# A change to a kernel

A Trainium2 kernel in raw Bass. Each change is traced through the code before it is run; then its result is given, and at the end why.

## The inputs

From the reference program:

~~~python
D_MODEL = 1024
BATCH = 1
SEQ = 256
DEPTH = 2
DEC_BATCH = 8
DEC_SEQ = 1
PAST_LEN = 2048
PAGE_SIZE = 128
N_EVEN = (DEPTH + 1) // 2
N_ODD = DEPTH // 2
MIX_A = D_MODEL // 2
MIX_B = D_MODEL - MIX_A
HG_HEAD_DIM = 128
HG_HEADS = MIX_A // HG_HEAD_DIM
GDN_HEAD_DIM = 128
GDN_HEADS = MIX_B // GDN_HEAD_DIM
GDN_CONV = 4
POOL_WINDOWS = (2, 4, 8, 16)
POOL_GROUPS = len(POOL_WINDOWS)
POOL_GROUP_DIM = D_MODEL // POOL_GROUPS
POOL_BUF = max(POOL_WINDOWS) - 1
D_FF = ((8 * D_MODEL // 3 + 127) // 128) * 128
IN_EVEN = 4 * MIX_A + 4 * MIX_B + 2 * GDN_HEADS
HG_CHUNK = 32
GDN_CHUNK = 64
EPS = 1e-6
kernel_name = 'hybrid_hgrn2_gdn_pool_decoder_step'
~~~

The reference program's inputs, by name, type and shape:

~~~text
x_prompt: float32 [1, 256, 1024]
x_sample: float32 [8, 1, 1024]
state_hgrn: float32 [1, 8, 4, 128, 128]
state_gdn: float32 [1, 8, 4, 128, 128]
state_gdn_conv: float32 [1, 8, 3, 1536]
state_pool: float32 [1, 8, 15, 1024]
hgrn_lb: float32 [1, 512]
w_in_even: float32 [1, 1024, 4104]
hgrn_norm_w: float32 [1, 128]
gdn_conv_w: float32 [1, 4, 1536]
gdn_a_log: float32 [1, 4]
gdn_dt_bias: float32 [1, 4]
gdn_norm_w: float32 [1, 128]
w_out_even: float32 [1, 1024, 1024]
pool_w_in: float32 [1, 1024, 1024]
pool_w_group: float32 [1, 4, 256, 256]
pool_scale: float32 [1, 1024]
norm_ffn1: float32 [2, 1024]
ffn1_w_gate: float32 [2, 1024, 2816]
ffn1_w_up: float32 [2, 1024, 2816]
ffn1_w_down: float32 [2, 2816, 1024]
norm_mix: float32 [2, 1024]
norm_ffn2: float32 [2, 1024]
ffn2_w_gate: float32 [2, 1024, 2816]
ffn2_w_up: float32 [2, 1024, 2816]
ffn2_w_down: float32 [2, 2816, 1024]
final_norm: float32 [1024]
~~~

## The kernel

This version passes the check below. Parts that the changes do not touch are left out, as marked.

~~~python
from contextlib import ExitStack
import numpy as np
import concourse.bass as bass
from concourse import mybir
F32 = mybir.dt.float32
F32R = mybir.dt.float32r
BF16 = mybir.dt.bfloat16
U16 = mybir.dt.uint16
ALU = mybir.AluOpType
ACT = mybir.ActivationFunctionType
P = 128
EPS = 1e-6
PROMPT, NSAMP = 256, 8
TOK = PROMPT + NSAMP
CH = PROMPT // P
D, DFF = 1024, 2816
KD, KF = D // P, DFF // P
BLK = 256
NB = DFF // BLK
# ... lines 20 to 24 left out
PBUF = max(WINDOWS) - 1
PAD = PBUF + 1
LEVELS = 7
# ... lines 28 to 33 stand in the diff
S_FFN = [0, FFN_SLOTS + 40, 2 * FFN_SLOTS + 40, 3 * FFN_SLOTS + 50]
S_PROJ = FFN_SLOTS
S_WOUT = S_PROJ + 32
S_PIN = 3 * FFN_SLOTS + 40
S_PGRP = S_PIN + 8
TOTAL = 4 * FFN_SLOTS + 50
assert S_PGRP + 2 == S_FFN[3] and S_FFN[3] + FFN_SLOTS == TOTAL
C_NORM, C_SCALE, C_CONV, C_HGN, C_GDN, NPAR = 0, 56, 64, 112, 113, 114
def build(nc, A, O_):
# ... lines 43 to 48 left out
    FFN_NORM = [0, 2, 3, 5]
    ctx = ExitStack()
    with ctx:
        def sb(name, shape, dt=F32, on=None):
            return (on or ctx).enter_context(nc.sbuf_tensor(name, shape, dt))
# ... lines 54 to 59 left out
        hn = sb("hn", [P, KD, TOK])
        rstd = sb("rstd", [P, TOK])
        ident = sb("ident", [P, P])
        mean_w = sb("mean_w", [P, P])
# ... lines 64 to 67 left out
        par = sb("par", [P, NPAR])
        HM = sb("HM", [P, P])
        eps = sb("eps", [P, 1])
        WAB = sb("WAB", [P, KD, 8])
        SEL = sb("SEL", [P, 4, NSAMP])
        ab8 = sb("ab8", [8, 8])
        with ExitStack() as ffn_space:
            x_hi = sb("x_hi", [P, KD, TOK], F32R, ffn_space)
            x_lo = sb("x_lo", [P, KD, TOK], F32R, ffn_space)
            a_hi = sb("a_hi", [P, KF, TOK], F32R, ffn_space)
            a_lo = sb("a_lo", [P, KF, TOK], F32R, ffn_space)
            sg = sb("sg", [P, 2, TOK], on=ffn_space)
            pr = sb("pr", [P, 2, TOK], on=ffn_space)
        XH = sb("XH", [P, KD * TOK])
        XL = sb("XL", [P, KD * TOK])
        HS1, HS2, TOTS = XL[:, 0:512], XL[:, 512:1024], XL[:, 1024:2048]
        PT = sb("PT", [P, 32, TOK])
        C = sb("C", [P, CT, TOK])
# ... lines 86 to 91 stand in the diff
        CROW = TU[:, :, :].rearrange("p i n -> p (i n)")[:, 0:CT * P]
        XVK = sb("XVK", [P, 24, P])
        X = XVK[:, 0:8, :]
# ... lines 95 to 100 left out
        PTf = PT[:, :, :].rearrange("p a b -> p (a b)")
        QP, KS = PTf[:, 16 * TOK:16 * TOK + 1024], PTf[:, 16 * TOK + 1024:16 * TOK + 2048]
        ATT = PTf[:, 16 * TOK + 2048:16 * TOK + 3072].rearrange("p (i n) -> p i n", n=P)
        HVT = PTf[:, 0:1024].rearrange("p (i n) -> p i n", n=P)
        HKT = PTf[:, 1024:2048].rearrange("p (i n) -> p i n", n=P)
# ... lines 106 to 119 left out
        KVH = sb("KVH", [P, 2, 32], F32R)
# ... lines 121 to 132 left out
        ps = ctx.enter_context(nc.psum_tensor("ps", [P, 8, 512], F32))
# ... lines 134 to 136 left out
        psB = ps[:, 6:8, :].rearrange("p b (i n) -> p (b i) n", n=P)
        psAf, psCf = [ps[:, b:b + 2, :].rearrange("p b n -> p (b n)") for b in (4, 0)]
# ... lines 139 to 149 stand in the diff
            if name not in stage_sem:
# ... lines 151 to 156 stand in the diff
            for r in bufs:
                eng.wait_ge(st(f"samp_out{r}"), 32 if r < 2 else 16)
# ... lines 159 to 165 left out
        def _(sp):
            def load(s, src, i=None):
                if s >= RAW:
                    sp.wait_ge(lo_done, v(s - RAW + 1, i, 8))
                sp.dma_start(raw[:, s % RAW, :], src).then_inc(raw_in[s % RAW], 16)
            def cols(w, half, c0):
                return w[half * 512:(half + 1) * 512, :].rearrange("(k p) n -> p k n", p=P)[:, :, bass.ds(c0, BLK)]
            def load4(s, src, i=None):
                if s >= RAW:
                    sp.wait_ge(lo_done, v(s - RAW + 1, i, 8))
                sp.dma_start(raw[:, s % RAW, :].rearrange("p (k n) -> p k n", k=4), src)\
                    .then_inc(raw_in[s % RAW], 16)
            def ffn(n):
                s0 = S_FFN[n]
# ... lines 180 to 182 left out
                with sp.Fori(0, NB // 2) as i:
                    for q in range(8):
                        c0 = i * (2 * BLK) + (1 + q // 4) * BLK
                        load4(s0 + 4 + q, cols((wg, wu)[q // 2 % 2], q % 2, c0), i)
                s1 = s0 + 4 * NB
# ... lines 188 to 193 left out
            for n, b in enumerate(PROJ):
                for half in range(2):
                    load4(S_PROJ + 2 * n + half, cols(w_in[0], half, b * BLK))
            for q, (n, half) in enumerate(WO):
                load4(S_WOUT + q, cols(w_out[0], half, n * BLK))
            ffn(1)
            ffn(2)
            for q in range(8):
                load4(S_PIN + q, cols(pool_in[0], q % 2, q // 2 * BLK))
# ... lines 203 to 226 stand in the diff
            act.wait_ge(st("gb_u"), 1)
            A.activation(GB[:, 6, :], GB[:, 7, :], ACT.Sigmoid).then_inc(st("beta"), 1)
            link(A.activation(GB[:, 1, :], GB[:, 0, :], ACT.Abs))
            link(A.activation(GB[:, 3, :], GB[:, 1, :], ACT.Exp, scale=-1.0))
            A.activation(ab8[:, 2:3], ab8[:, 1:2], ACT.Exp)
            A.activation(GB[:, 4, :], GB[:, 3, :], ACT.Ln, bias=1.0).then_inc(st("gb_ln"), 1)
# ... lines 233 to 237 left out
            A.activation(C[:, 0:8, :], C[:, 0:8, :], ACT.Silu).then_inc(st("conv_silu"), 1)
            slots(14, 15)
            act.wait_ge(st("conv_silu"), 1)
            A.activation(hn[:, :, :], C[:, 0:8, :], ACT.Square).then_inc(st("norm_sq"), 1)
            slots(15, 16)
            act.wait_ge(st("tok_T"), 1)
            A.copy(SMALL[:, 0:32], ps[:, 6, 0:32]).then_inc(st("gb_tok"), 1)
            act.wait_ge(st("conv"), 2)
            A.activation(C[:, 8:12, :], C[:, 8:12, :], ACT.Silu).then_inc(st("conv_silu"), 1)
            act.wait_ge(st("gb_rows_mm"), 1)
            A.activation(SMALL[:, 96:128], ps[:, 7, 0:32], ACT.Exp)
            A.copy(SMALL[:, 128:160], ps[:, 7, 32:64]).then_inc(st("bs"), 1)
# ... lines 250 to 254 left out
            A.activation(SMALL[:, 48:56], SMALL[:, 40:48], ACT.Exp, scale=-1.0).then_inc(st("ebt"), 1)
# ... lines 256 to 258 left out
            A.activation(RN[:, 0:TOK], ps[0:8, 7, 0:TOK], ACT.Sqrt, bias=eps[0:8, 0:1]).then_inc(st("norm_root"), 1)
# ... lines 260 to 271 left out
            act.wait_ge(p_ready, 10)
# ... lines 273 to 283 left out
            A.activation(SMALL[:, 224:256].rearrange("p (h b) -> p h b", h=4), qa[:, :, PROMPT:TOK],
                         ACT.Silu).then_inc(st("hg_in"), 1)
            slots(28, 29)
            act.wait_ge(st("vt_T"), 1)
            A.copy(VT[:, :, :], psB).then_inc(st("vt"), 1)
# ... lines 289 to 291 left out
            A.copy(KVH[:, 1, :], WV[:, 0, :]).then_inc(st("kv_hi"), 1)
            slots(31, 32)
            evac(15)
            act.wait_ge(p_ready, 16)
            act.wait_ge(st("hvt_T"), 1)
            act.wait_ge(st("hg_in"), 1)
            A.copy(HVT, psC).then_inc(st("hvt"), 1)
            gates = [lambda: A.activation(PT[:, 12:16, :], PT[:, 12:16, :], ACT.Sigmoid),
                     lambda: A.activation(PT[:, 28:32, :], PT[:, 28:32, :], ACT.Silu).then_inc(st("gates"), 1)]
            for l in range(1, LEVELS):
# ... lines 302 to 304 left out
                A.copy(half_cols(Xf, l, 0), half_cols(psAf, l, 0)).then_inc(st("inv_xc"), 1)
# ... lines 306 to 317 left out
                if l < LEVELS - 1:
                    act.wait_ge(st("inv_u"), l)
                    A.copy(U[:, :, :], psC).then_inc(st("inv"), 1)
# ... lines 321 to 323 left out
            A.copy(HKT, psC).then_inc(st("hkt"), 1)
            act.wait_ge(st("hs1_mm"), 1)
            A.copy(HS1, ps[:, 2, :]).then_inc(st("hs1"), 1)
            act.wait_ge(st("s1_mm"), 1)
            A.copy(S1[:, :, :], psA[:, 0:4, :]).then_inc(st("s1"), 1)
            act.wait_ge(st("ho_mm"), 1)
            samples_stored(act, (2, 3))
            A.copy(O[:, 0:4, 0:PROMPT], psC.rearrange("p (h c) t -> p h (c t)", h=4)).then_inc(st("o_a"), 1)
# ... lines 332 to 334 left out
            A.activation(hn[:, 0:4, :], O[:, 0:4, :], ACT.Square).then_inc(st("norm_sq"), 1)
            act.wait_ge(st("norm_ss"), 2)
            act.wait_ge(st("qk_n"), 2)
            A.activation(RN[0:4, :], ps[0:4, 0, 0:TOK], ACT.Sqrt, bias=eps[0:4, 0:1]).then_inc(st("norm_root"), 1)
            act.wait_ge(st("o_mm"), 1)
            A.copy(O[:, 4:8, 0:P], psA[:, 0:4, :])
            A.copy(O[:, 4:8, P:2 * P], psA[:, 4:8, :]).then_inc(st("o_b"), 1)
            act.wait_ge(st("o_b"), 1)
            A.activation(hn[:, 4:8, :], O[:, 4:8, :], ACT.Square).then_inc(st("norm_sq"), 1)
            act.wait_ge(st("norm_ss"), 3)
            A.activation(RN2[:, :], ps[0:4, 6, 0:TOK], ACT.Sqrt, bias=eps[0:4, 0:1]).then_inc(st("norm_root"), 1)
            samples_stored(act, (4, 5))
            for k in range(KD):
                if k % 4 == 0:
                    act.wait_ge(st("o_norm"), 2 * (k // 4) + 2)
# ... lines 350 to 366 stand in the diff
            act.wait_ge(st("prow_T"), 1)
            nc.scalar.copy(C[0:23, 0:4, 0:256], ps[0:23, 4:6, :].rearrange("p b (i n) -> p (b i) n", n=256))\
                .then_inc(st("prow"), 1)
            tick(S_PGRP)
            tick(S_PGRP + 1)
            norm(5)
        @block.scalar
        def _(act):
# ... lines 375 to 379 left out
            def tick(s, i=None):
                w = s + LEAD
                if w >= TOTAL:
                    return
                if w >= SPL:
                    act.wait_ge(used, v(w - SPL + 1, i, 8))
                act.wait_ge(raw_in[w % RAW], v(16 * (w // RAW + 1), i, 16 * 8 // RAW))
                nc.scalar.copy(w_hi[:, w % SPL, :], raw[:, w % RAW, :]).then_inc(hi_done, 1)
# ... lines 388 to 411 stand in the diff
                    nc.scalar.copy(a_hi[:, bass.ds(f, 2), :], pr[:, :, :]).then_inc(ahi_done, 1)
                def blk(b, i=None):
                    s = s0 + 4 * (b - b0)
# ... lines 415 to 420 stand in the diff
                    tick(s + 3, i)
                blk(b0)
                with act.Fori(0, NB // 2) as i:
                    blk(b0 + 1, i)
                    blk(b0 + 2, i)
                s1 = s0 + 4 * NB
                tick(s1)
                round_a(b0 + NB - 1)
# ... lines 429 to 435 left out
                norm(FFN_NORM[n] + 1)
                tick(s1 + KF - 1)
            act.wait_ge(x_T, 1)
            nc.scalar.copy(par[:, :], ps[:, 0, 0:NPAR]).then_inc(st("par_ok"), 1)
            for s in range(-LEAD, 0):
                tick(s)
# ... lines 442 to 461 stand in the diff
                    tick(S_PROJ + q)
            def conv(c0, n):
                dve.wait_ge(st("tap0"), n)
                for j in range(CONV - 2, -1, -1):
                    back = CONV - 1 - j
                    for c in range(c0, c0 + 4):
                        w = C_CONV + j * CT + c
                        ins = V.scalar_tensor_tensor(C[:, c, back:PROMPT], PT[:, 16 + c, 0:PROMPT - back],
                                                     par[:, w:w + 1], C[:, c, back:PROMPT], ALU.mult, ALU.add)
# ... lines 471 to 476 stand in the diff
            V.tensor_tensor(headm[:, :], f3[:, :, 0], f3[:, :, 1], ALU.add)
            link(V.tensor_tensor(diagm[:, :], f3[:, 0, :], f3[:, 1, :], ALU.add))
            for b in range(2, NSAMP):
                if b < 4:
                    V.tensor_tensor(diagm[:, :], diagm[:, :], f3[:, b, :], ALU.add)
                ins = V.tensor_tensor(headm[:, :], headm[:, :], f3[:, :, b], ALU.add)
# ... lines 483 to 489 stand in the diff
            link(V.tensor_copy(GB[:, 7, :], ps[0:8, 7, 0:TOK]))
            V.tensor_scalar(GB[:, 0, :], GB[:, 7, :], ab8[:, 0:1], None, ALU.add).then_inc(st("gb_u"), 1)
# ... lines 492 to 497 left out
            V.tensor_scalar(GB[:, 5, :], GB[:, 2, :], ab8[:, 2:3], -1.0, ALU.mult, ALU.mult).then_inc(st("gb_g"), 1)
# ... lines 499 to 502 left out
            dve.wait_ge(p_ready, 6)
            def wall(j):
                return par[:, C_CONV + j * CT:C_CONV + (j + 1) * CT].unsqueeze(2).broadcast_to([P, CT, NSAMP])
# ... lines 506 to 528 left out
            V.tensor_scalar(SMALL[:, 40:48], ps[:, 6, 32:40], -1.0, None, ALU.mult).then_inc(st("ncum"), 1)
# ... lines 530 to 537 left out
            V.tensor_scalar(RN[:, 0:TOK], RN[:, 0:TOK], qscale[:, 0:1], None, ALU.mult).then_inc(st("norm_r"), 1)
# ... lines 539 to 558 left out
            V.tensor_tensor(DEC[:, :, :], DEC[:, :, :], psB, ALU.mult).then_inc(st("aqk"), 1)
# ... lines 560 to 562 left out
            V.tensor_tensor(QE[:, :, :], QE[:, :, :], C[:, 0:4, P:2 * P], ALU.mult).then_inc(st("qe"), 1)
# ... lines 564 to 584 left out
            V.tensor_tensor(hb(kq), C[:, 4:8, smp], C[:, 0:4, smp], ALU.mult).then_inc(st("samp_kq"), 1)
# ... lines 586 to 588 left out
            V.tensor_tensor(vn, tmp2, SMALL[:, 128:160], ALU.mult).then_inc(st("samp_vn"), 1)
            def kv_parts(y, keys, values):
# ... lines 591 to 593 left out
                hi = KVH[:, :, :].bitcast(F32)
# ... lines 595 to 598 left out
                V.tensor_tensor(hb(v3[:, 1, :]), values, hb(hi[:, 1, :]), ALU.subtract).then_inc(st("kv3"), 1)
# ... lines 600 to 611 left out
            V.tensor_tensor(WV[:, 3, :], SMALL[:, 192:224], SMALL[:, 224:256], ALU.mult).then_inc(st("samp_kq"), 1)
            V.tensor_scalar(QP, QP, DH ** -0.5, None, ALU.mult).then_inc(st("hg_q"), 1)
# ... lines 614 to 618 left out
            def level_update(l):
                half = 1 << l
                n = 1024 // (2 * half)
                off = sum(1024 >> (m + 1) for m in range(l))
                if l == 0:
# ... lines 624 to 627 left out
                    k4 = KS.rearrange("p (h j two) -> p h j two", h=4, two=2)[:, :, :, 0]
                    lb, rb = left, right
                else:
# ... lines 631 to 633 left out
                    k4 = KS.rearrange("p (j two r) -> p j two r", two=2, r=half)[:, :, 0, :]
# ... lines 635 to 638 left out
                V.tensor_tensor(nxt, left, right, ALU.mult).then_inc(st("hg_lvl"), 1)
                tots.append(TOTS[:, off:off + n])
            dve.wait_ge(used, S_PROJ + 32)
# ... lines 642 to 654 left out
            for r in range(LEVELS + 1):
                dve.wait_ge(st("hg_att"), r + 1)
                if r == 0:
                    dve.wait_ge(st("hg_merge"), 1)
                    V.copy_predicated(ATT[:, :, :], mask(2 * LEVELS), psC).then_inc(st("hg_merge"), 1)
                    V.tensor_tensor(QP.rearrange("p (h t) -> p h t", h=4), QP.rearrange("p (h t) -> p h t", h=4), g,
                                    ALU.mult).then_inc(st("hg_lvl"), 1)
# ... lines 662 to 702 left out
            V.tensor_tensor(VT[:, 4:8, :], VT[:, 4:8, :], VN[:, 4:8, :], ALU.subtract).then_inc(st("rhs1"), 1)
# ... lines 704 to 709 left out
            def gated(y):
                o, gate = O[:, 4 * y:4 * y + 4, :], PT[:, 12 + 16 * y:16 + 16 * y, :]
# ... lines 712 to 717 left out
                V.tensor_tensor(o, o, ps[:, 4 * y:4 * y + 4, 0:TOK], ALU.mult).then_inc(st("o_norm"), 1)
                dve.wait_ge(st("gates"), 2)
                dve.wait_ge(st("o_norm"), 2 * y + 1)
                V.tensor_tensor(o, o, gate, ALU.mult).then_inc(st("o_norm"), 1)
                for k in range(4 * y, 4 * y + 4):
                    dve.wait_ge(st("o_hi"), k + 1)
                    V.tensor_tensor(x_lo[:, k, :], O[:, k, :], x_hi[:, k, :].bitcast(F32), ALU.subtract)\
# ... lines 725 to 730 left out
            def out_ended(d):
                return used, S_WOUT + WO.index((d // 2, 1)) + 1
# ... lines 733 to 742 stand in the diff
            wa = PTf[:, KD * W:2 * KD * W].rearrange("p (k t) -> p k t", k=KD)
# ... lines 744 to 757 stand in the diff
            for gi, w in enumerate(WINDOWS):
                lo, back = w - 1, w // 2
                link(V.tensor_tensor(dst[:, 2 * gi:, lo:end], src[:, 2 * gi:, lo:end],
                                     src[:, 2 * gi:, lo - back:end - back], ALU.add))
                win = dst[:, 2 * gi:2 * gi + 2, PAD:PAD + PROMPT]
                u = up[:, 2 * gi:2 * gi + 2, PAD:PAD + PROMPT]
                out = hn[:, 2 * gi:2 * gi + 2, :]
                V.scalar_tensor_tensor(out[:, :, 16:PROMPT], win[:, :, 16:], 1.0 / w, u[:, :, 16:], ALU.mult,
                                       ALU.subtract)
                link(V.tensor_tensor(out[:, :, 0:16], win[:, :, 0:16],
                                     cnt[:, gi, :].unsqueeze(1).broadcast_to([P, 2, 16]), ALU.mult))
                V.tensor_tensor(out[:, :, 0:16], out[:, :, 0:16], u[:, :, 0:16], ALU.subtract)
                if gi == 0:
                    dve.wait_ge(st("pool_hist"), 1)
                us = up[:, 2 * gi:2 * gi + 2, PAD + PROMPT:]
# ... lines 773 to 775 left out
                V.scalar_tensor_tensor(out[:, :, PROMPT:TOK], tmp, 1.0 / w, us, ALU.mult, ALU.subtract)\
                    .then_inc(st("pool_d"), 2)
                src, dst = dst, (wb if dst is wa else wa)
            dve.wait_ge(st("pool_d"), 8)
            for k in range(KD):
                dve.wait_ge(st("pool_hi"), k + 1)
                V.tensor_tensor(x_lo[:, k, :], hn[:, k, :], x_hi[:, k, :].bitcast(F32), ALU.subtract)\
# ... lines 783 to 790 stand in the diff
            def link(ins):
                chain[0] += 1
                ins.then_inc(dve_chain, 1)
                dve.wait_ge(dve_chain, chain[0])
            def tick(s, i=None):
                w = s + LEAD
                if w >= TOTAL:
                    return
# ... lines 799 to 831 stand in the diff
                    dve.wait_ge(ahi_done, v(b + 1, i, 2))
                    f = 2 * (b - b0) if i is None else i * 4 + 2 * (b - b0)
                    nc.vector.tensor_tensor(a_lo[:, bass.ds(f, 2), :], pr[:, :, :],
                                            a_hi[:, bass.ds(f, 2), :].bitcast(F32), ALU.subtract)\
                        .then_inc(alo_done, 1)
                def blk(b, i=None):
                    s = s0 + 4 * (b - b0)
                    if b > b0:
                        prod(b - 1, i)
                    tick(s, i)
# ... lines 842 to 851 stand in the diff
                    blk(b0 + 2, i)
                s1 = s0 + 4 * NB
                prod(b0 + NB - 1)
                tick(s1)
                lo_a(b0 + NB - 1)
                for f in range(1, 5):
                    tick(s1 + f)
                dve.wait_ge(alo_done, b0 + NB)
                with dve.Fori(0, 2 if n < 3 else 1) as i:
                    for f in range(5, 13):
# ... lines 862 to 869 stand in the diff
            nc.vector.memset(ones[:, :], 1.0).then_inc(const_done, 1)
            dve.wait_ge(x_T, 2)
            for d in range(KD):
                nc.vector.tensor_copy(x[:, d, :], ps[:, d, 0:TOK]).then_inc(x_done, 1)
# ... lines 874 to 900 stand in the diff
                ins = tr(ps[:, 6, c * 24:(c + 1) * 24], ROWS2[0:24, c * P:(c + 1) * P], ident[0:24, 0:24])
            ins.then_inc(st("conv_hist_T"), 1)
            pe.wait_ge(st("ab_in"), 48)
            for k in range(KD):
                ins = mm(ps[0:8, 7, 0:TOK], WAB[:, k, :], hn[:, k, :], start=k == 0, stop=k == KD - 1)
            ins.then_inc(st("gb_mm"), 1)
            slots(6, 14)
            pe.wait_ge(p_ready, 6)
            pe.wait_ge(st("conv_hist"), 1)
            for c in range(CT):
                ins = tr(ps[0:11, 4 + c // 4, c % 4 * P:(c % 4 + 1) * P], PT[:, 16 + c, PROMPT - 3:TOK], ident[:, :])
# ... lines 912 to 994 left out
            pe.wait_ge(p_ready, 16)
# ... lines 996 to 1106 left out
            for h in range(4):
                ins = mm(psB[:, 4 + h, :], KT[:, 4 + h, :], VN[:, 4 + h, :], start=True, stop=True)
# ... lines 1109 to 1112 left out
            for q, (n, half) in enumerate(WO):
# ... lines 1114 to 1119 left out
                for k4 in range(4):
                    k = 4 * half + k4
                    pe.wait_ge(st("o_lo"), k + 1)
                    for j in range(2):
                        ins = three(ps[:, 2 * n + j, 0:TOK], s, k4 * BLK + j * P, x_hi[:, k, :], x_lo[:, k, :],
# ... lines 1125 to 1138 stand in the diff
            for d in range(KD):
                ins = mm(ps[:, 1, 8 * d:8 * d + 8], PBUFR[0:120, d * P:(d + 1) * P], SEL[0:120, d // 2, :],
                         start=True, stop=True)
            ins.then_inc(st("pool_hist"), 1)
            for d in range(KD):
                ins = tr(ps[0:23, 4 + d // 4, d % 4 * P:(d % 4 + 1) * P], up[:, d, PAD + PROMPT - PBUF:PAD + TOK],
                         ident[:, :])
            ins.then_inc(st("prow_T"), 1)
            pe.wait_ge(st("pool_d"), 8)
            pe.wait_ge(st("prow"), 1)
            for q in range(2):
                pe.wait_ge(lo_done, S_PGRP + q + 1)
                for g2 in range(2):
                    g = 2 * q + g2
                    for j in range(2):
                        for kk in range(2):
                            pe.wait_ge(st("pool_lo"), 2 * g + kk + 1)
                            ins = three(ps[:, 2 * g + j, 0:TOK], S_PGRP + q, (2 * g2 + kk) * BLK + j * P,
                                        x_hi[:, 2 * g + kk, :], x_lo[:, 2 * g + kk, :], kk == 0, kk == 1)
                ins.then_inc(used, 1)
            norm(5)
        @block.tensor
        def _(pe):
            mm = nc.tensor.matmul
            def three(out, s, c0, hi, lo, first, last):
                wh = w_hi[:, s % SPL, c0:c0 + P]
                wl = w_lo[:, s % SPL, c0:c0 + P]
# ... lines 1166 to 1202 stand in the diff
                s1 = s0 + 4 * NB
                def down(f, ds, i=None):
                    hi, lo = (a_hi[:, f, :], a_lo[:, f, :]) if i is None else \
                        [a[:, bass.ds(i * 8 + f, 1), :].rearrange("p a t -> p (a t)") for a in (a_hi, a_lo)]
                    for d in ds:
                        ins = three(ps[:, d, 0:TOK], s1 + f, d * P, hi, lo, f == 0, f == KF - 1)
# ... lines 1209 to 1219 stand in the diff
                        down(f, range(8), i).then_inc(used, 1)
                for f in range(18, KF - 2):
                    pe.wait_ge(lo_done, s1 + f + 1)
                    down(f, range(8)).then_inc(used, 1)
                pe.wait_ge(lo_done, s1 + KF)
                pe.wait_ge(alo_done, b0 + NB)
                for d in range(KD):
                    ins = down(KF - 2, [d])
                    if d == KD - 1:
                        ins.then_inc(used, 1)
                    down(KF - 1, [d]).then_inc(res_done, 1)
                norm(nn + 1, frees_slot=True)
            pe.wait_ge(st("consts"), 1)
            pe.wait_ge(par_in, 16 * 11)
            nc.tensor.transpose(ps[:, 0, 0:NPAR], X[0:NPAR, 0, :], ident[0:NPAR, 0:NPAR]).then_inc(x_T, 1)
            pe.wait_ge(x_in, 48)
            pe.wait_ge(st("par_ok"), 1)
            for d in range(KD):
                for c in range(3):
                    n = P if c < CH else NSAMP
                    ins = nc.tensor.transpose(ps[:, d, c * P:c * P + n], PTf[0:n, c * D + d * P:c * D + (d + 1) * P],
                                              ident[0:n, 0:n])
            ins.then_inc(x_T, 1)
# ... lines 1243 to 1254 stand in the diff
                    b = (0, 2, 4)[c] + d // 4
                    ins = nc.tensor.transpose(ps[0:n, b, d % 4 * P:(d % 4 + 1) * P], hn[:, d, c * P:c * P + n],
# ... lines 1257 to 1259 left out
        def _(pool):
# ... lines 1261 to 1269 left out
            for src, r in rows:
                pool.dma_start(prow[8 * r:8 * r + 8, :], src.rearrange("(k p) -> k p", p=P)).then_inc(par_in, 16)
            pool.dma_start(prow[C_CONV:C_HGN, :], conv_w[0].rearrange("j (c p) -> (j c) p", p=P)).then_inc(par_in, 16)
            pool.dma_start(prow[C_HGN:C_HGN + 1, :], hgn).then_inc(par_in, 16)
            pool.dma_start(prow[C_GDN:C_GDN + 1, :], gdn_n).then_inc(par_in, 16)
            for c in range(2):
                pool.dma_start(PTf[:, c * D:(c + 1) * D], x_prompt[0, c * P:(c + 1) * P, :]).then_inc(x_in, 16)
            pool.dma_start(PTf[0:NSAMP, 2 * D:3 * D], x_sample[:, 0, :]).then_inc(x_in, 16)
# ... lines 1278 to 1316 left out
            def store(dst, src):
                outs[0] += 16
                pool.dma_start(dst, src).then_inc(st("stored"), 16)
            store(conv_s[0, :, 0:CONV - 2, :], state_conv[0, :, 1:CONV - 1, :])
            store(pool_s[0, :, 0:PBUF - 1, :], state_pool[0, :, 1:PBUF, :])
            pool.wait_ge(x_done, 8 * 2)
# ... lines 1323 to 1330 left out
            def load_state(j):
                src = (state_gdn if j < 4 else state_hgrn)[0, :, j % 4]
                pool.dma_start(SV(j), src.rearrange("b k v -> k b v")).then_inc(st(f"samp_in{j if j < 6 else j - 6}"), 16)
# ... lines 1334 to 1341 left out
            pool.wait_ge(used, S_PROJ + 32)
# ... lines 1343 to 1356 left out
            pool.wait_ge(x_done, 8 * 5)
# ... lines 1358 to 1382 left out
    arrays, ins, outs = {}, [], []
# ... lines 1384 to 1392 left out
~~~

## The check

Each version is built for the chip and then run in the instruction-level simulator with its race detector on. The run must end, and the outputs must be finite and agree with the reference within bounds. A version can fail by a data race, a semaphore race, a deadlock, NaN or inf, wrong values, a read of memory that it has not written, or a refusal by the build. The simulator fills memory that was never written with NaN and refuses most reads of bytes that still belong to an earlier tile.

## Change 1, to the kernel above

~~~diff
--- before.py
+++ after.py
@@ -28,6 +28,7 @@
 SLOT = 1024
 RAW, SPL = 4, 4
 LEAD = SPL - 1
+SSB = 0
 FFN_SLOTS = NB * 4 + KF
 PROJ = [10, 11, 8, 9, 12, 13, 2, 3, 0, 1, 4, 5, 6, 7, 14, 15]
 WO = [(0, 0), (1, 0), (0, 1), (1, 1), (2, 0), (2, 1), (3, 0), (3, 1)]
@@ -86,6 +87,9 @@
         O = sb("O", [P, KD, TOK])
         DEC = sb("DEC", [P, 8, P])
         AT = sb("AT", [P, 8, P])
+        with ExitStack() as xw_space:
+            xw_hi = sb("xw_hi", [P, KD, TOK], F32R, xw_space)
+            xw_lo = sb("xw_lo", [P, KD, TOK], F32R, xw_space)
         TU = sb("TU", [P, 16, P])
         T = TU[:, 0:8, :]
         U = TU[:, 8:16, :]
@@ -139,11 +143,11 @@
         Xf = X.rearrange("p i n -> p (i n)")
         raw_in = [sem(f"raw_in{r}") for r in range(RAW)]
         (hi_done, lo_done, used, silu_done, prod_done, ahi_done, alo_done, res_done,
-         x_done, sq_done, ss_done, root_done, rstd_done, hn_done, xhi_done, xlo_done, p_ready, const_done,
+         x_done, sq_done, ss_done, root_done, rstd_done, hn_done, xhi_done, xlo_done, xwhi_done, xwlo_done, gate_done, sg_done, p_ready, const_done,
          par_in, x_in, x_T, dve_chain, act_chain, pool_chain) = [sem(n) for n in (
              "hi_done", "lo_done", "used", "silu_done", "prod_done", "ahi_done",
              "alo_done", "res_done", "x_done", "sq_done", "ss_done", "root_done", "rstd_done", "hn_done", "xhi_done",
-             "xlo_done", "p_ready", "const_done", "par_in", "x_in", "x_T", "dve_chain",
+             "xlo_done", "xwhi_done", "xwlo_done", "gate_done", "sg_done", "p_ready", "const_done", "par_in", "x_in", "x_T", "dve_chain",
              "act_chain", "pool_chain")]
         stage_sem = {}
         def st(name):
@@ -151,6 +155,7 @@
                 stage_sem[name] = sem(name)
             return stage_sem[name]
         block = ctx.enter_context(nc.Block())
+        rstd2 = rstd[:, :].unsqueeze(1).broadcast_to([P, 2, TOK])
         def v(base, i, per):
             return base if i is None else base + i * per
         def samples_stored(eng, bufs=range(6)):
@@ -203,24 +208,28 @@
             for q in range(2):
                 load4(S_PGRP + q, pool_grp[0, 2 * q:2 * q + 2].rearrange("g (k p) n -> p (g k) n", p=P))
             ffn(3)
-        def even_scalar(act, tick, link, round_h, norm):
+        def even_scalar(act, tick, link, norm, normed):
             A = nc.scalar
             def slots(lo, hi):
                 for q in range(lo, hi):
                     tick(S_PROJ + q)
-                    if q % 2 == 0 and q:
+                    if q % 2 == 0 and q > 4:
                         evac(q // 2 - 1)
             def evac(n):
                 b = PROJ[n]
                 act.wait_ge(used, S_PROJ + 2 * n + 2)
-                A.copy(PT[:, 2 * b:2 * b + 2, :], ps[:, 2 * (n % 2):2 * (n % 2) + 2, 0:TOK]).then_inc(p_ready, 1)
+                if n == 2:
+                    act.wait_ge(p_ready, 2)
+                z = 2 * ((n + 1) % 2)
+                A.copy(PT[:, 2 * b:2 * b + 2, :], ps[:, z:z + 2, 0:TOK]).then_inc(p_ready, 1)
             def tap0(c0):
                 act.wait_ge(p_ready, c0 // 2 + 2 if c0 == 8 else (2 if c0 == 4 else 4))
                 for c in range(c0, c0 + 4):
                     w = C_CONV + (CONV - 1) * CT + c
                     ins = A.activation(C[:, c, 0:PROMPT], PT[:, 16 + c, 0:PROMPT], ACT.Identity, scale=par[:, w:w + 1])
                 ins.then_inc(st("tap0"), 1)
-            slots(0, 6)
+            normed(1, S_PROJ)
+            slots(2, 6)
             act.wait_ge(st("conv_hist_T"), 1)
             A.copy(CB[:, :, :], ps[:, 6, 0:CT * 24].rearrange("p (c r) -> p c r", c=CT)).then_inc(st("conv_hist"), 1)
             tap0(4)
@@ -350,17 +359,14 @@
                 A.copy(x_hi[:, k, :], O[:, k, :]).then_inc(st("o_hi"), 1)
             for q in range(8):
                 tick(S_WOUT + q)
-            norm(2)
-        def odd_scalar(act, tick, norm):
-            for n in range(4):
-                tick(S_PIN + 2 * n)
-                tick(S_PIN + 2 * n + 1)
-                act.wait_ge(used, S_PIN + 2 * n + 2)
-                if n == 0:
-                    act.wait_ge(st("pad_zero"), 1)
-                up = PTf[:, 0:KD * (PAD + TOK)].rearrange("p (k t) -> p k t", k=KD)
-                nc.scalar.copy(up[:, 2 * n:2 * n + 2, PAD:], ps[:, 2 * n:2 * n + 2, 0:TOK])\
-                    .then_inc(st("pool_u"), 1)
+                if q in (3, 4):
+                    norm(2, range(2 * q - 6, 2 * q - 4))
+            norm(2, range(4, 8))
+        def odd_scalar(act, tick, norm, root):
+            tick(S_PIN)
+            root(4)
+            for q in range(1, 8):
+                tick(S_PIN + q)
             for k in range(KD):
                 act.wait_ge(st("pool_d"), k + 1)
                 nc.scalar.copy(x_hi[:, k, :], hn[:, k, :]).then_inc(st("pool_hi"), 1)
@@ -388,24 +394,31 @@
             def square(n, d):
                 act.wait_ge(x_done, 8 * n + d + 1)
                 nc.scalar.activation(hn[:, d, :], x[:, d, :], ACT.Square).then_inc(sq_done, 1)
-            def round_h(n, k, src):
-                act.wait_ge(hn_done, 8 * n + k + 1)
-                nc.scalar.copy(x_hi[:, k, :], src[:, k, :]).then_inc(xhi_done, 1)
-            def norm(n):
-                for d in range(KD):
+            def round_h(k):
+                act.wait_ge(hn_done, k + 1)
+                nc.scalar.copy(x_hi[:, k, :], hn[:, k, :]).then_inc(xhi_done, 1)
+            def norm(n, tiles=range(KD)):
+                for d in tiles:
                     square(n, d)
+                    if n < 6:
+                        nc.scalar.activation(xw_hi[:, d, :], x[:, d, :], ACT.Identity,
+                                             scale=par[:, 8 * n + d:8 * n + d + 1]).then_inc(xwhi_done, 1)
+            def root(n):
                 act.wait_ge(ss_done, n + 1)
-                nc.scalar.activation(rstd[:, :], ps[:, 0, 0:TOK], ACT.Sqrt, bias=eps[:, 0:1]).then_inc(root_done, 1)
-                for k in range(KD if n < 6 else 0):
-                    round_h(n, k, hn)
+                nc.scalar.activation(rstd[:, :], ps[:, SSB, 0:TOK], ACT.Sqrt, bias=eps[:, 0:1]).then_inc(root_done, 1)
+            def normed(n, s):
+                root(n)
+                for q in range(2):
+                    for k in range(4 * q, 4 * q + 4):
+                        round_h(k)
+                    tick(s + q)
             def ffn(n):
                 s0, b0 = S_FFN[n], NB * n
                 def silu(b, i=None):
-                    act.wait_ge(used, v(s0 + 4 * (b - b0) + 2, i, 8))
+                    act.wait_ge(gate_done, v(b + 1, i, 2))
                     if b:
                         act.wait_ge(prod_done, v(b, i, 2))
-                    st4 = 4 * ((b - b0) % 2)
-                    nc.scalar.activation(sg[:, :, :], ps[:, st4:st4 + 2, 0:TOK], ACT.Silu).then_inc(silu_done, 1)
+                    nc.scalar.activation(sg[:, :, :], pr[:, :, :], ACT.Silu).then_inc(silu_done, 1)
                 def round_a(b, i=None):
                     act.wait_ge(prod_done, v(b + 1, i, 2))
                     f = 2 * (b - b0) if i is None else i * 4 + 2 * (b - b0)
@@ -415,6 +428,8 @@
                     tick(s, i)
                     if b > b0:
                         round_a(b - 1, i)
+                    else:
+                        root(FFN_NORM[n])
                     tick(s + 1, i)
                     tick(s + 2, i)
                     silu(b, i)
@@ -442,20 +457,21 @@
             act.wait_ge(const_done, 1)
             norm(0)
             ffn(0)
-            even_scalar(act, tick, link, round_h, norm)
+            even_scalar(act, tick, link, norm, normed)
             mixer_space_free(act)
             ffn(1)
             ffn(2)
-            odd_scalar(act, tick, norm)
+            odd_scalar(act, tick, norm, root)
             act.wait_ge(st("stored"), 16 * 5)
             ffn(3)
+            root(6)
             for c in range(3):
                 act.wait_ge(st("y_T"), c + 1)
                 n = P if c < CH else NSAMP
                 src = ps[0:n, (0, 2, 4)[c]:(0, 2, 4)[c] + 2, :]
                 nc.scalar.copy(PTf[0:n, c * D:(c + 1) * D].rearrange("p (a b) -> p a b", a=2), src)\
                     .then_inc(st("y_ok"), 1)
-        def even_vector(dve, tick, link, residual, norm):
+        def even_vector(dve, tick, link, residual, weighted, normed):
             V = nc.vector
             def slots(lo, hi):
                 for q in range(lo, hi):
@@ -471,6 +487,15 @@
                     if j:
                         link(ins)
                 return ins
+            normed(1, S_PROJ)
+            def evac(n):
+                dve.wait_ge(used, S_PROJ + 2 * n + 2)
+                b, z = PROJ[n], 2 * ((n + 1) % 2)
+                V.tensor_tensor(PT[:, 2 * b:2 * b + 2, :], ps[:, z:z + 2, 0:TOK], rstd2, ALU.mult)\
+                    .then_inc(p_ready, 1)
+            evac(0)
+            slots(2, 4)
+            evac(1)
             link(V.tensor_tensor(fold[:, :], ident[0:96, 0:32], ident[0:96, 32:64], ALU.add))
             link(V.tensor_tensor(fold[:, :], fold[:, :], ident[0:96, 64:96], ALU.add))
             f3 = fold[:, :].rearrange("p (h b) -> p h b", h=4)
@@ -483,7 +508,7 @@
                 if b < NSAMP - 1:
                     link(ins)
             ins.then_inc(st("fold_ok"), 1)
-            slots(0, 6)
+            slots(4, 6)
             dve.wait_ge(st("gb_mm"), 1)
             dve.wait_ge(st("ab_in"), 48)
             dve.wait_ge(st("consts"), 2)
@@ -733,10 +758,14 @@
             for q in range(8):
                 tick(S_WOUT + q)
                 if q in (3, 4, 6):
-                    residual(1.0, out_ended, {3: range(0, 2), 4: range(2, 4), 6: range(4, 6)}[q])
-            residual(1.0, out_ended, range(6, 8))
-            norm(2)
-        def odd_vector(dve, tick, link, residual, norm):
+                    residual(1.0, out_ended, None, {3: range(0, 2), 4: range(2, 4), 6: range(4, 6)}[q])
+                if q in (4, 6):
+                    for d in range(q - 4, q - 2):
+                        weighted(2, d)
+            residual(1.0, out_ended, None, range(6, 8))
+            for d in range(4, 8):
+                weighted(2, d)
+        def odd_vector(dve, tick, link, residual, root_inverse):
             V = nc.vector
             W = PAD + TOK
             up = PTf[:, 0:KD * W].rearrange("p (k t) -> p k t", k=KD)
@@ -744,14 +773,21 @@
             wb = PTf[:, 2 * KD * W:3 * KD * W].rearrange("p (k t) -> p k t", k=KD)
             cnt = SMALL[:, 0:64].rearrange("p (g t) -> p g t", g=4)
             dve.wait_ge(x_done, 8 * 5)
-            V.memset(up[:, :, 0:PAD], 0.0).then_inc(st("pad_zero"), 1)
+            tick(S_PIN)
+            root_inverse(4)
+            V.memset(up[:, :, 0:PAD], 0.0)
             for gi, w in enumerate(WINDOWS):
                 link(V.memset(cnt[:, gi, :], 1.0 / w))
                 for t in range(w - 1):
                     ins = V.memset(cnt[:, gi, t:t + 1], 1.0 / (t + 1))
                 link(ins)
-            for q in range(8):
+            for q in range(1, 8):
                 tick(S_PIN + q)
+                if q % 2:
+                    dve.wait_ge(used, S_PIN + q + 1)
+                    z = (q + 1) % 8
+                    V.tensor_tensor(up[:, q - 1:q + 1, PAD:], ps[:, z:z + 2, 0:TOK], rstd2, ALU.mult)\
+                        .then_inc(st("pool_u"), 1)
             dve.wait_ge(st("pool_u"), 4)
             src, dst = up, wa
             end = PAD + PROMPT
@@ -783,8 +819,7 @@
                     .then_inc(st("pool_lo"), 1)
             tick(S_PGRP)
             tick(S_PGRP + 1)
-            residual(par[:, C_SCALE:C_SCALE + 8], lambda d: (used, S_PGRP + d // 4 + 1))
-            norm(5)
+            residual(par[:, C_SCALE:C_SCALE + 8], lambda d: (used, S_PGRP + d // 4 + 1), 5)
         @block.vector
         def _(dve):
             chain = [0]
@@ -799,33 +834,57 @@
                 dve.wait_ge(hi_done, v(w + 1, i, 8))
                 nc.vector.tensor_tensor(w_lo[:, w % SPL, :], raw[:, w % RAW, :],
                                         w_hi[:, w % SPL, :].bitcast(F32), ALU.subtract).then_inc(lo_done, 1)
-            def lo_h(n, k):
-                dve.wait_ge(xhi_done, 8 * n + k + 1)
+            def lo_h(k):
+                dve.wait_ge(xhi_done, k + 1)
                 nc.vector.tensor_tensor(x_lo[:, k, :], hn[:, k, :], x_hi[:, k, :].bitcast(F32), ALU.subtract)\
                     .then_inc(xlo_done, 1)
-            def residual(scale, ended, tiles=range(KD)):
+            def residual(scale, ended, n=None, tiles=range(KD)):
                 for d in tiles:
                     dve.wait_ge(*ended(d))
                     sc = scale if isinstance(scale, float) else scale[:, d:d + 1]
                     nc.vector.scalar_tensor_tensor(x[:, d, :], ps[:, d, 0:TOK], sc, x[:, d, :], ALU.mult, ALU.add)\
                         .then_inc(x_done, 1)
-            def norm(n):
+                    if n is not None and n < 6 and d:
+                        weighted(n, d - 1)
+                if n is not None and n < 6:
+                    weighted(n, KD - 1)
+            def weighted(n, d):
+                dve.wait_ge(xwhi_done, 8 * n + d + 1)
+                nc.vector.scalar_tensor_tensor(xw_lo[:, d, :], x[:, d, :], par[:, 8 * n + d:8 * n + d + 1],
+                                               xw_hi[:, d, :].bitcast(F32), ALU.mult, ALU.subtract)\
+                    .then_inc(xwlo_done, 1)
+            def root_inverse(n):
                 dve.wait_ge(root_done, n + 1)
                 nc.vector.reciprocal(rstd[:, :], rstd[:, :]).then_inc(rstd_done, 1)
                 dve.wait_ge(rstd_done, n + 1)
+            def normed(n, s=None):
+                root_inverse(n)
                 for k in range(KD):
                     nc.vector.scalar_tensor_tensor(hn[:, k, :], x[:, k, :], par[:, 8 * n + k:8 * n + k + 1],
                                                    rstd[:, :], ALU.mult, ALU.mult).then_inc(hn_done, 1)
                     if k and n < 6:
-                        lo_h(n, k - 1)
+                        lo_h(k - 1)
+                    if k == 4 and n < 6:
+                        tick(s)
                 if n < 6:
-                    lo_h(n, KD - 1)
+                    lo_h(KD - 1)
+                    tick(s + 1)
             def ffn(n):
                 s0, b0 = S_FFN[n], NB * n
+                def gate(b, i=None):
+                    dve.wait_ge(used, v(s0 + 4 * (b - b0) + 2, i, 8))
+                    if b > b0:
+                        dve.wait_ge(alo_done, v(b, i, 2))
+                    st4 = 4 * ((b - b0 + 1) % 2)
+                    nc.vector.tensor_tensor(pr[:, :, :], ps[:, st4:st4 + 2, 0:TOK], rstd2, ALU.mult)\
+                        .then_inc(gate_done, 1)
+                def factor(b, i=None):
+                    dve.wait_ge(silu_done, v(b + 1, i, 2))
+                    nc.vector.tensor_tensor(sg[:, :, :], sg[:, :, :], rstd2, ALU.mult).then_inc(sg_done, 1)
                 def prod(b, i=None):
-                    dve.wait_ge(silu_done, v(b + 1, i, 2))
+                    dve.wait_ge(sg_done, v(b + 1, i, 2))
                     dve.wait_ge(used, v(s0 + 4 * (b - b0) + 4, i, 8))
-                    st4 = 4 * ((b - b0) % 2) + 2
+                    st4 = 4 * ((b - b0 + 1) % 2) + 2
                     nc.vector.tensor_tensor(pr[:, :, :], sg[:, :, :], ps[:, st4:st4 + 2, 0:TOK], ALU.mult)\
                         .then_inc(prod_done, 1)
                 def lo_a(b, i=None):
@@ -842,10 +901,12 @@
                     tick(s + 1, i)
                     if b > b0:
                         lo_a(b - 1, i)
+                    else:
+                        root_inverse(FFN_NORM[n])
+                    gate(b, i)
                     tick(s + 2, i)
+                    factor(b, i)
                     tick(s + 3, i)
-                    if b > b0:
-                        dve.wait_ge(alo_done, v(b, i, 2))
                 blk(b0)
                 with dve.Fori(0, NB // 2) as i:
                     blk(b0 + 1, i)
@@ -862,8 +923,7 @@
                         tick(s1 + f, i)
                 for f in range(13, KF - 1 if n == 3 else 13):
                     tick(s1 + f)
-                residual(0.5, lambda d: (res_done, 8 * n + d + 1))
-                norm(FFN_NORM[n] + 1)
+                residual(0.5, lambda d: (res_done, 8 * n + d + 1), FFN_NORM[n] + 1)
                 tick(s1 + KF - 1)
             nc.vector.memset(mean_w[:, :], 1.0 / D)
             nc.vector.memset(eps[:, :], EPS)
@@ -874,27 +934,34 @@
             dve.wait_ge(st("par_ok"), 1)
             for s in range(-LEAD, 0):
                 tick(s)
-            norm(0)
+            for d in range(KD):
+                weighted(0, d)
             ffn(0)
-            even_vector(dve, tick, link, residual, norm)
+            even_vector(dve, tick, link, residual, weighted, normed)
             mixer_space_free(dve)
             ffn(1)
             ffn(2)
-            odd_vector(dve, tick, link, residual, norm)
+            odd_vector(dve, tick, link, residual, root_inverse)
             dve.wait_ge(st("stored"), 16 * 5)
             ffn(3)
-        def even_tensor(pe, mm, three, blk_slot, norm):
+            normed(6)
+        def even_tensor(pe, mm, three, blk_slot, first_slot, xw_slot, norm):
             tr = nc.tensor.transpose
-            nwait = (lambda k: (xlo_done, 8 * 1 + k + 1))
+            nwait = (lambda k: (xlo_done, k + 1))
+            first_slot(S_PROJ, 2, 1)
+            xw_slot(S_PROJ + 1, 1, 2, 1)
+            pe.wait_ge(root_done, 2)
+            for q in range(2):
+                xw_slot(S_PROJ + 2 + q, q, 0)
             def slots(lo, hi):
                 for q in range(lo, hi):
                     n = q // 2
                     if n >= 2 and q % 2 == 0:
                         pe.wait_ge(p_ready, n - 1)
-                    blk_slot(S_PROJ + q, q % 2, 2 * (n % 2), None, nwait if n == 0 else None)
+                    blk_slot(S_PROJ + q, q % 2, 2 * ((n + 1) % 2), None, nwait if n == 2 else None)
             ch = [(c, h) for c in range(2) for h in range(4)]
             hc = [(h, c) for h in range(4) for c in range(2)]
-            slots(0, 6)
+            slots(4, 6)
             pe.wait_ge(st("consts"), 2)
             pe.wait_ge(st("hist_in"), 16)
             for c in range(CT):
@@ -1125,14 +1192,18 @@
                                     k == 0, k == KD - 1)
                 ins.then_inc(used, 1)
             norm(2)
-        def odd_tensor(pe, mm, three, blk_slot, norm):
+        def odd_tensor(pe, mm, three, first_slot, xw_slot, norm):
             tr = nc.tensor.transpose
             W = PAD + TOK
             up = PTf[:, 0:KD * W].rearrange("p (k t) -> p k t", k=KD)
-            for n in range(4):
-                for half in range(2):
-                    kw = (lambda k: (xlo_done, 8 * 4 + k + 1)) if n == 0 else None
-                    blk_slot(S_PIN + 2 * n + half, half, 2 * n, None, kw)
+            first_slot(S_PIN, 2, 4)
+            for q in range(1, 8):
+                banks = (2 * (q // 2) + 2) % 8
+                if banks == SSB and q % 2 == 0:
+                    pe.wait_ge(root_done, 5)
+                elif q % 2 == 0:
+                    pe.wait_ge(x_done, 8 * 4 + banks + 2)
+                xw_slot(S_PIN + q, q % 2, banks, 4 if q == 1 else None)
             pe.wait_ge(st("pool_u"), 4)
             pe.wait_ge(st("pbuf_in"), 16)
             pe.wait_ge(st("consts"), 3)
@@ -1166,37 +1237,49 @@
                 mm(out, wh, hi, start=first, stop=False)
                 mm(out, wh, lo, start=False, stop=False)
                 return mm(out, wl, hi, start=False, stop=last)
-            def blk_slot(s, half, banks, i=None, k_wait=None):
+            def blk_slot(s, half, banks, i=None, k_wait=None, hi=x_hi, lo=x_lo):
                 pe.wait_ge(lo_done, v(s + 1, i, 8))
                 for k4 in range(4):
                     k = 4 * half + k4
                     if k_wait:
                         pe.wait_ge(*k_wait(k))
                     for j in range(2):
-                        ins = three(ps[:, banks + j, 0:TOK], s, k4 * BLK + j * P, x_hi[:, k, :], x_lo[:, k, :],
+                        ins = three(ps[:, banks + j, 0:TOK], s, k4 * BLK + j * P, hi[:, k, :], lo[:, k, :],
                                     k == 0, k == KD - 1)
                 ins.then_inc(used, 1)
                 return ins
-            def norm(n, frees_slot=False):
-                for d in range(KD):
+            def xw_slot(s, half, banks, n=None, i=None):
+                blk_slot(s, half, banks, i, n is not None and (lambda k: (xwlo_done, 8 * n + k + 1)), xw_hi, xw_lo)
+            def norm(n, tiles=range(4), frees_slot=False):
+                for d in tiles:
                     pe.wait_ge(sq_done, 8 * n + d + 1)
-                    ins = mm(ps[:, 0, 0:TOK], mean_w[:, :], hn[:, d, :], start=d == 0, stop=d == KD - 1)
+                    ins = mm(ps[:, SSB, 0:TOK], mean_w[:, :], hn[:, d, :], start=d == 0, stop=d == KD - 1)
                     if d == 0 and frees_slot:
                         ins.then_inc(used, 1)
-                ins.then_inc(ss_done, 1)
+                    if d == KD - 1:
+                        ins.then_inc(ss_done, 1)
+            def first_slot(s, banks, n):
+                pe.wait_ge(x_done, 8 * n + banks + 2)
+                xw_slot(s, 0, banks, n)
+                norm(n, range(4, KD))
             def ffn(n):
                 s0, b0, nn = S_FFN[n], NB * n, FFN_NORM[n]
                 def blk(b, i=None):
                     s = s0 + 4 * (b - b0)
-                    banks = 4 * ((b - b0) % 2)
+                    banks = 4 * ((b - b0 + 1) % 2)
                     for q in range(4):
                         if b and q == 0:
                             pe.wait_ge(silu_done, v(b, i, 2))
                         if b and q == 2:
                             pe.wait_ge(prod_done, v(b, i, 2))
-                        kw = (lambda k: (xlo_done, 8 * nn + k + 1)) if (b == b0 and q < 2) else None
-                        blk_slot(s + q, q % 2, banks + 2 * (q // 2), i, kw)
+                        if b == b0 and q == 0:
+                            first_slot(s, banks, nn)
+                        else:
+                            if b == b0 and q == 2:
+                                pe.wait_ge(x_done, 8 * nn + 8)
+                            xw_slot(s + q, q % 2, banks + 2 * (q // 2), nn if b == b0 and q == 1 else None, i)
                 blk(b0)
+                pe.wait_ge(root_done, nn + 1)
                 with pe.Fori(0, NB // 2) as i:
                     blk(b0 + 1, i)
                     blk(b0 + 2, i)
@@ -1209,11 +1292,11 @@
                     return ins
                 pe.wait_ge(lo_done, s1 + 2)
                 pe.wait_ge(alo_done, b0 + NB - 1)
-                down(0, range(4, 8))
-                down(1, range(4, 8))
+                down(0, range(4))
+                down(1, range(4))
                 pe.wait_ge(prod_done, b0 + NB)
-                down(0, range(4)).then_inc(used, 1)
-                down(1, range(4)).then_inc(used, 1)
+                down(0, range(4, 8)).then_inc(used, 1)
+                down(1, range(4, 8)).then_inc(used, 1)
                 with pe.Fori(0, 2) as i:
                     for f in range(2, 10):
                         pe.wait_ge(lo_done, v(s1 + f + 1, i, 8))
@@ -1243,12 +1326,13 @@
             pe.wait_ge(const_done, 1)
             norm(0)
             ffn(0)
-            even_tensor(pe, mm, three, blk_slot, norm)
+            even_tensor(pe, mm, three, blk_slot, first_slot, xw_slot, norm)
             ffn(1)
             ffn(2)
-            odd_tensor(pe, mm, three, blk_slot, norm)
+            odd_tensor(pe, mm, three, first_slot, xw_slot, norm)
             ffn(3)
-            pe.wait_ge(hn_done, 8 * 7)
+            norm(6, range(4, KD))
+            pe.wait_ge(hn_done, 8 * 2)
             for c in range(3):
                 n = P if c < CH else NSAMP
                 for d in range(KD):
~~~

### Trace

1. Hunks in order.
- New constant `SSB = 0`. `xw_hi`/`xw_lo` ([P, 8, 264] F32R) are allocated and released just before `TU` and `XVK`.
- New semaphores `xwhi_done, xwlo_done, gate_done, sg_done`; `rstd2` is a broadcast view of `rstd`.
- Scalar: projection evacuations 0 and 1 leave it, and later evacuations swap bank pairs. `norm` writes squares and `xw_hi`, and `root` is separate. `silu` reads `pr`. The odd `pool_u` copies go.
- Vector: `weighted` writes `xw_lo`, and `normed` serves only norms 1 and 6. `gate`/`factor` are new, as are evacuations 0/1 and the odd ones.
- Tensor: `first_slot`/`xw_slot`, norm sums split 0-3 and 4-7, FFN banks swapped, `down` halves swapped.

2. Does the new pair overlay something live? Each tile is 8·264·4 = 8448 B, 16896 together. `TU` is 8192 and `XVK` 12288, 20480 in all, so the peak does not grow. From `x_hi`, `ffn_space` takes 16896 + 46464 + 4224 = 67584 B. `XH, XL, PT, C, O` take 71808, and `DEC, AT` bring the start of `TU` to 80000. The xw pair and the FFN tiles are therefore disjoint. The pair does cover `TU`, `X` and the following 8:16 tiles, plus 512 B of tile 16.

3. First use: `X[0:NPAR, 0, :]` holds the parameter rows. The PE transpose raises `x_T` to 1, and Scalar waits for that before copying `par`. `norm(0)` comes later. Is the Scalar read `scale=par[...]` ordered after its own copy? `square` waits `x_done`, which needs `x_T` 2, which PE raises only after `par_ok`. Ordered through that chain.

4. FFN entry, n=0, nn=0. PE `norm(0)` puts tiles 0-3 into bank 0, each behind `sq_done`, hence behind `x_done`, hence behind the Vector read of that bank. `first_slot(s, 4, 0)` waits `x_done` 6 and writes banks 4,5, whose tiles were read at counts 5 and 6. Then tiles 4-7 finish the sum and `ss_done` becomes 1. The interleaved matmuls are in other banks; the Trainium skill's PSUM page says `first_mm` clears only its own bank, so the open sum survives. q=2 waits `x_done` 8 for banks 6,7. Block b0+1 goes to banks 0-3 behind `root_done` 1.

5. Could that entry hang? Scalar: `tick(s)`, `root`, `tick(s+1)`. `root` needs PE to finish slot s, which needs `lo_done` s+1, produced at `tick(s-3)`, and `xwlo_done` 4. Vector produces those in `residual`, waiting `xwhi_done`, which Scalar raises after each `x_done`. Vector `tick(s+1)` then waits for Scalar's `tick(s+1)` after `root`; nothing before it needs Vector. The chain advances.

6. `sg` and `pr` for blocks 0, 1 and last. `gate(0)` writes `pr` at `used` s0+2; `silu(0)` waits `gate_done` 1; `factor(0)` waits `silu_done` 1; `prod(0)` waits `sg_done` 1 and `used` s0+4 and overwrites `pr`, already read by silu. `round_a(0)` waits `prod_done` 1 and `lo_a(0)` waits `ahi_done` 1. `gate(1)` waits `alo_done` 1, which replaces the removed wait. `silu(1)` overwrites `sg` behind `prod_done` 1. Inside the loop every target moves by 2 per trip. For the last block `gate` waits alo b0+10, and `prod` follows on the same engine behind `sg_done`. The value is silu(g·r)·r·u, as required.

7. Banks in the loop: block b uses 4·((b-b0+1)%2). PE q=0 waits `silu_done` b, implying `gate(b-1)`, so `gate(b-2)` has read that pair. q=2 waits `prod_done` b. Block 10 sits in banks 4-7, so `down` starts with tiles 0-3 behind `alo_done` b0+10 (block 9 consumed), and 4-7 wait `prod_done` b0+11. The swap is consistent.

8. Is `rstd` overwritten by `root(n+1)` while `factor` or `gate` reads it? The root waits `ss_done`, then squares, then `x_done`, which Vector raises after those instructions. Closed. `root_done` counts 0..6 in order: ffn 0, normed 1, ffn 2, 3, odd 4, ffn 5, final 6.

9. Projection start. `first_slot(S_PROJ, 2, 1)` waits `x_done` 12 for banks 2,3; slots 2,3 use banks 0,1 behind `root_done` 2. Vector `evac(0)` reads 2,3 and `evac(1)` reads 0,1. Slot 4 returns to banks 2,3 at `p_ready` 1; slot 6 to 0,1 at `p_ready` 2. Scalar `evac(2)` first waits `p_ready` 2, so the two incrementing engines are ordered. `nwait` is on n==2 with counts 1..8, matching `xlo_done` now used only once. `gb_mm` reads `hn` after those waits.

10. `normed(1)` interlock: Scalar rounds 0-3, then `tick(S_PROJ)`; Vector ticks at k=4, after `lo_h(3)`. Scalar needs `hn_done` 4, already raised. PE slot 3 needs that tick and gets it. `evac(1)` at `used` S_PROJ+4 needs only slots up to 3. No cycle.

11. Late bank parity: evacuation 15 now reads banks 0,1, where `psC` lies. PE's printed `pe.wait_ge(p_ready, 16)` stands just after the slots. The bodies after it are left out.

12. Norm 2: Vector q=3 makes tiles 0,1 at `used` S_WOUT+3; Scalar's `norm(2, 0..1)` follows its tick 3. Vector tick 4 waits for Scalar tick 4, after those squares, whose `x_done` 17,18 exist. Tiles 2,3 go likewise; `weighted` 2,3 sits at q=6. Does overwriting TU/X here race with PE mixer reads? `used` at S_WOUT comes from later matmuls, and the Trainium skill's TensorE page says matmuls complete in program order. Ordered.

13. Odd part: slot pairs use banks 2,4,6,0. Waits are `x_done` 36, 38, 40 and `root_done` 5. Vector reads z=2,4,6,0 into `up` tiles 0,2,4,6; `pool_u` reaches 4. The removed `pad_zero` had only the moved Scalar copy as waiter. The new tensor_tensor takes a single PSUM input plus SBUF `rstd2`, a legal pair.

14. End: `hn_done` is 8 from norm 1 plus 8 from norm 6, and PE waits 16. `norm(6, range(4, KD))` completes `ss_done` 7. Bank 0 is read by root before the transposes.

15. What of Pool's accesses to `TU`/`XVK` while xw is live? The places of `ROWS2`, `PBUFR`, `SV`, and any constant scratch are left out, and Pool is unchanged. `fold` was moved behind `evac(1)`, at `used` S_PROJ+4, after the last xw read there. No printed line shows a conflict.

16. Weighing: every printed wait, bank and count agrees. The riskiest access is the xw pair over `TU`/`XVK`; PE use is closed by `dve.wait_ge(used, ...)` in `evac(1)` and `out_ended`. An unseen Pool DMA there would be the likeliest fault, a data race. The forecast is a pass.

Verdict before the run: it passes the check (chance of passing: 74 in 100).

### Result

The version passed the check.

## Why change 1 passed

A near version deadlocked:

~~~text
DeadlockException: Deadlock detected!
simulate(): machine quiescent with 56 timeline(s) still parked — deadlock:
  core 0 I-1103: parked on SemWait { wait: SyncWait { sync_type: semaphore, id: 117, ant_name: Some("hn_done"), wait_mode: sem_ge_imm, wait_value: Some(9), wait_reg: None }, receive_overhead_ns: 8 }
  core 0 I-233: parked on SemWait { wait: SyncWait { sync_type: semaphore, id: 105, ant_name: Some("lo_done"), wait_mode: sem_ge_imm, wait_value: Some(70), wait_reg: None }, receive_overhead_ns: 0 }
[cut]
~~~

From that version to this one:

~~~diff
--- before.py
+++ after.py
@@ -395,7 +395,7 @@
                 act.wait_ge(x_done, 8 * n + d + 1)
                 nc.scalar.activation(hn[:, d, :], x[:, d, :], ACT.Square).then_inc(sq_done, 1)
-            def round_h(n, k, src):
-                act.wait_ge(hn_done, 8 * n + k + 1)
-                nc.scalar.copy(x_hi[:, k, :], src[:, k, :]).then_inc(xhi_done, 1)
+            def round_h(k):
+                act.wait_ge(hn_done, k + 1)
+                nc.scalar.copy(x_hi[:, k, :], hn[:, k, :]).then_inc(xhi_done, 1)
             def norm(n, tiles=range(KD)):
                 for d in tiles:
@@ -411,5 +411,5 @@
                 for q in range(2):
                     for k in range(4 * q, 4 * q + 4):
-                        round_h(n, k, hn)
+                        round_h(k)
                     tick(s + q)
             def ffn(n):
@@ -835,6 +835,6 @@
                 nc.vector.tensor_tensor(w_lo[:, w % SPL, :], raw[:, w % RAW, :],
                                         w_hi[:, w % SPL, :].bitcast(F32), ALU.subtract).then_inc(lo_done, 1)
-            def lo_h(n, k):
-                dve.wait_ge(xhi_done, 8 * n + k + 1)
+            def lo_h(k):
+                dve.wait_ge(xhi_done, k + 1)
                 nc.vector.tensor_tensor(x_lo[:, k, :], hn[:, k, :], x_hi[:, k, :].bitcast(F32), ALU.subtract)\
                     .then_inc(xlo_done, 1)
@@ -864,9 +864,9 @@
                                                    rstd[:, :], ALU.mult, ALU.mult).then_inc(hn_done, 1)
                     if k and n < 6:
-                        lo_h(n, k - 1)
+                        lo_h(k - 1)
                     if k == 4 and n < 6:
                         tick(s)
                 if n < 6:
-                    lo_h(n, KD - 1)
+                    lo_h(KD - 1)
                     tick(s + 1)
             def ffn(n):
@@ -948,5 +948,5 @@
         def even_tensor(pe, mm, three, blk_slot, first_slot, xw_slot, norm):
             tr = nc.tensor.transpose
-            nwait = (lambda k: (xlo_done, 8 * 1 + k + 1))
+            nwait = (lambda k: (xlo_done, k + 1))
             first_slot(S_PROJ, 2, 1)
             xw_slot(S_PROJ + 1, 1, 2, 1)
@@ -1333,5 +1333,5 @@
             ffn(3)
             norm(6, range(4, KD))
-            pe.wait_ge(hn_done, 8 * 7)
+            pe.wait_ge(hn_done, 8 * 2)
             for c in range(3):
                 n = P if c < CH else NSAMP
~~~

The place most easily broken is the absolute count of `hn_done`, `xhi_done` and `xlo_done`. Before the change every norm raised `hn_done`, and norms 0 to 5 raised the other two. Now only the `normed` calls do: norm 1 raises all three, and `normed(6)` raises `hn_done` alone. The first use must therefore count from 1: `act.wait_ge(hn_done, k + 1)`, `dve.wait_ge(xhi_done, k + 1)` and `(xlo_done, k + 1)`. The end must expect `8 * 2`, as the code has it.

The near version kept `8 * n + k + 1`. At n=1 Scalar's first rounding waits for `hn_done` 9, which is the message's I-1103. By the code Vector raises `hn_done` to 2, then `lo_h(1, 0)` waits for `xhi_done` 9, so neither moves. `tick(S_PROJ)` is never reached. With `S_PROJ` = 66, `lo_done` stays at 69. The parked `lo_done` 70 is likely PE's wait for slot `S_PROJ + 3` or the load of slot 73; the message does not name the engine.

PE's `8 * 1 + k + 1` and `8 * 7` would also fail: `xlo_done` ends at 8 and `hn_done` at 16 (not run separately). The deciding rule, that a wait cannot exceed the increments that precede it, comes from the code and the message.

On a chip. No chip run of this version is shown, and a pass in the simulator leaves that open.

The trace in hindsight. The forecast was right. Steps 9, 10 and 14 decided it: counts 1..8 for `xlo_done`, Scalar's rounds against `hn_done` 4, and 8 + 8 = 16 at the end. The `xhi_done` wait in `lo_h` was not counted by name.

Step 6 is false in "every target moves by 2 per trip": the `used` waits in `gate` and `prod` move by 8, as in `v(s0 + 4 * (b - b0) + 2, i, 8)`. The conclusion stands. Step 5 is false for the entry it treats, n=0, in "Vector produces those in `residual`": there the loop `weighted(0, d)` before `ffn(0)` produces them, and for norm 2 the `weighted(2, d)` calls in `even_vector` do. They wait for `xwhi_done` as well, so the absence of a cycle stands.

Steps 11 and 15 rested partly on left-out lines. The pass settles, for the simulator, step 15's doubt over Pool traffic in `TU` and `XVK`.

To carry over. When a change stops some calls of a helper from raising a semaphore, recount every absolute wait on it, on all engines, from the calls that remain, including the final wait.
